# A change to a kernel

A Trainium2 kernel in raw Bass. Each change is traced through the code before it is run; then its result is given, and at the end why.

## The inputs

From the reference program:

~~~python
D_MODEL = 1024
BATCH = 1
SEQ = 512
DEPTH = 1
N_MIXERS = 4
MIX_WIDTH = 256
HEAD_DIM = 64
N_HEADS = 4
NORM_EPS = 1e-6
NEG_INF = -1e30
GDN_CONV = 4
GDN_CHUNK = 64
SG_CHUNK = 128
SG_GROUPS = 4
SG_GROUP_DIM = MIX_WIDTH // SG_GROUPS
RWKV_DECAY_RANK = 64
RWKV_A_RANK = 64
RWKV_GN_EPS = 64e-5
RW_WIDTH = 3 * MIX_WIDTH + RWKV_DECAY_RANK + RWKV_A_RANK
NSA_KV_DIM = HEAD_DIM
NSA_CMP_LEN = 32
NSA_CMP_STRIDE = 16
NSA_CMP_RATIO = NSA_CMP_LEN // NSA_CMP_STRIDE
NSA_CMP_HIDDEN = 64
NSA_SEL_BLOCK = 64
NSA_N_SEL = 8
NSA_FORCE_BONUS = 1e4
NSA_WINDOW = 256
NSA_Q_BLOCK = 128
NSA_SEL_Q_BLOCK = 64
IN_SPLITS = (
    3 * MIX_WIDTH,
    N_HEADS,
    N_HEADS,
    MIX_WIDTH,
    MIX_WIDTH,
    MIX_WIDTH,
    MIX_WIDTH,
    RW_WIDTH,
    MIX_WIDTH,
    MIX_WIDTH,
    6 * NSA_KV_DIM,
    3 * N_HEADS,
    MIX_WIDTH,
    N_MIXERS * D_MODEL,
)
IN_OFFSETS = tuple(sum(IN_SPLITS[: i + 1]) for i in range(len(IN_SPLITS) - 1))
D_IN = sum(IN_SPLITS)
DEPTH_2 = 2
def setup_inputs(seed=0):
    out = dict(first_inputs(seed))
    for name, value in second_inputs(seed + 1).items():
        if name != "x":
            out[name + "_2"] = value
    return out
def setup_inputs(seed=0):
    import zlib
    import numpy as np
    out = dict(_drawn_inputs(seed))
    spreads = {}
    factors = {'sg_ln_gain': 4.47,
     'sg_ln_bias': 8.0,
     'sg_b_s': 3.12,
     'rw_w_up': 5.35,
     'rw_a0': 5.534,
     'rw_k_k': 4.156,
     'rw_k_a': 4.079,
     'rw_gn_bias': 8.0,
     'nsa_cmp_pos': 6.628,
     'norm_mix_g_2': 8.0,
     'norm_mlp_g_2': 2.785,
     'qk_gain_a_2': 8.0,
     'lambda_a_2': 6.512,
     'subln_g_a_2': 8.0,
     'qk_gain_b_2': 8.0,
     'gate_bias_2': 8.0}
    for name, (base, spread) in spreads.items():
        noise = np.random.default_rng([zlib.crc32(name.encode()), seed]).standard_normal(out[name].shape)
        drawn = base * np.exp(spread * noise) if base else spread * noise
        out[name] = jnp.asarray(drawn.astype(out[name].dtype))
    for name, factor in factors.items():
        out[name] = (out[name] * factor).astype(out[name].dtype)
    return out
~~~

## The kernel

This version passes the check below. Parts that the changes do not touch are left out, as marked.

~~~python
# ... lines 1 to 3 stand in the diff
import concourse.mybir as mybir
from concourse.alu_op_type import AluOpType as ALU
ACT = mybir.ActivationFunctionType
F32 = mybir.dt.float32
F32R = mybir.dt.float32r
I32 = mybir.dt.int32
AX_X = mybir.AxisListType.X
P = 128
T = 512
D = 1024
NT = T // P
ND = D // P
H = 4
E = 64
MIX = 256
EPS = 1e-6
NEG = -1e30
QKV0, A0, B0, Z0, U0, V0, SZ0 = 0, 768, 772, 776, 1032, 1288, 1544
RW0, RWZ0, NQ0, NKV0, NG0, NZ0, MERGE0 = 1800, 2696, 2952, 3208, 3592, 3604, 3860
TM_VS, TM_VW, TM_NG, TM_NZ, NS_W = 0, 64, 128, 140, 396
RING = 3
SLOT = 4096
STOP = None
LN_AND_EXP = "natural_log_exp_and_others"
class Signal:
# ... lines 29 to 33 left out
    def one(self):
        self.count += 1
        return self.sem, 1
    def dma(self):
        self.count += 16
        return self.sem, 16
    def at(self, k):
        assert k > 0
        return self.sem, self.base + k
# ... lines 43 to 50 left out
    def all_of_stage(self, k):
        return self.sem, self.base + k
    def all(self):
        return self.sem, self.count
class Stop(Exception):
    pass
def columns(w, lo, n, k0=0, nk=None):
    v = w.rearrange("(k p) c -> p k c", p=P)
    return v[:, k0:(v.shape[1] if nk is None else k0 + nk), lo:lo + n]
# ... lines 60 to 67 stand in the diff
            own = [(columns(a["w_branch"][0, 2 * half + i], c * P, P), (2 * ND + 2 * i) * P) for i in range(2)]
            plan.append((("merge", c, half), gates + own))
    for c in range(2):
        plan.append((("out", c), [(columns(a["w_out"][0], c * 512, 512), 0)]))
    for l in range(2):
# ... lines 73 to 86 left out
        for c in range(2):
            plan.append((("out", l, c), [(columns(a["w_out_2"][l], c * 512, 512), 0)]))
        for r in range(4):
            for c in range(2):
                plan.append((("up", l, 2 * r + c), [(columns(a["w_mlp_up_2"][l], (2 * r + c) * 512, 512), 0)]))
# ... lines 92 to 99 stand in the diff
        self.ring = nc.alloc_sbuf_tensor("weight_ring", [P, RING, SLOT], F32)
        self.lo = nc.alloc_sbuf_tensor_at("weight_ring_lo", [P, RING, SLOT], F32R, offset=at)
        self.hi = None
        self.landed = [Signal(nc, f"weights_landed_{s}") for s in range(RING)]
        self.released = []
        self.plan = weight_plan(arrays)
# ... lines 106 to 114 stand in the diff
        self.next_hi = self.next_lo = 0
        self.need = []
        count = [0] * RING
        for n, (_, parts) in enumerate(self.plan):
            count[n % RING] += 16 * len(parts)
            self.need.append(count[n % RING])
    def take(self, pe, key, width):
        n = self.number[key]
        pe.wait_ge(self.landed[n % RING].sem, self.need[n])
        s = self.ring[:, n % RING, :]
        return s[:, 0:SLOT // width * width].rearrange("p (k c) -> p k c", c=width)
    def piece(self, q):
        m, j = q // PIECES_OF_CHUNK, q % PIECES_OF_CHUNK
        n, width = self.in_parts[m], self.widths[m]
# ... lines 129 to 132 left out
    def split_hi(self, act):
        n, m, (w, hi, _) = self.piece(self.next_hi)
        if self.next_hi % PIECES_OF_CHUNK == 0:
            act.wait_ge(self.landed[n % RING].sem, self.need[n])
# ... lines 137 to 139 left out
        act.activation(hi, w, ACT.Copy).then_inc(self.hi_done, 1)
        self.next_hi += 1
    def split_lo(self, dve):
        n, m, (w, hi, lo) = self.piece(self.next_lo)
        dve.wait_ge(self.hi_done, self.next_lo + 1)
        dve.tensor_tensor(lo, w, hi.bitcast(F32), ALU.subtract).then_inc(self.lo_done, 1)
        self.next_lo += 1
    def pieces_until(self, key, ahead):
        n = self.number[key]
        m = self.in_parts.index(n)
        more = m + 1 < len(self.in_parts) and self.in_parts[m + 1] == n + 1
        return PIECES_OF_CHUNK * (m + 1) + (ahead if more else 0)
    def parts(self, key):
        n = self.number[key]
        m = self.in_parts.index(n)
        width = self.widths[m]
        view = lambda s: s[:, 0:ND * width].rearrange("p (k c) -> p k c", c=width)
        return view(self.hi[self.hi_slot[m]][:]), view(self.lo[:, n % RING, :])
    def wait_parts(self, pe, key, k):
        m = self.in_parts.index(self.number[key])
        if k % (ND // PIECES_OF_CHUNK) == 0:
            pe.wait_ge(self.lo_done, PIECES_OF_CHUNK * m + k * PIECES_OF_CHUNK // ND + 1)
    def release(self, signal):
        self.released.append((signal, signal.count))
    def feed(self, sp):
        limit = len(self.plan) if self.limit is None else self.limit
        while self.loaded < min(limit, len(self.released) + RING):
# ... lines 167 to 172 left out
            for view, offset, *among in self.plan[n][1]:
                _, k, c = view.shape
                if among:
                    dst = self.ring[:, n % RING, 0:k * among[0]].rearrange("p (k c) -> p k c", c=among[0])
                    dst = dst[:, :, offset:offset + c]
                else:
                    dst = self.ring[:, n % RING, offset:offset + k * c].rearrange("p (k c) -> p k c", c=c)
# ... lines 180 to 182 left out
ARENA = 31488
# ... lines 184 to 192 left out
PAR_SPLIT = PAR["c_2"]
# ... lines 194 to 196 left out
        self.scores = Signal(nc, "scores_done")
# ... lines 198 to 204 left out
class Normalisation:
    def __init__(self, kernel, gain, shift, rs, dst, by_class=False):
        self.gain, self.shift, self.rs, self.dst, self.xT, self.by_class = gain, shift, rs, dst, kernel.xT, by_class
        self.scaled, self.shifted = kernel.scaled, kernel.shifted
    def vector(self, dve):
        from_ = (lambda v: v.rearrange("p (m c) -> p c m", c=NT)) if self.by_class else (lambda v: v)
        to = (lambda v: v.rearrange("p (c m) -> p c m", c=NT)) if self.by_class else (lambda v: v)
        for k in range(ND):
            dve.scalar_tensor_tensor(to(self.dst[:, k, :]), from_(self.xT[:, k, :]), self.gain(k), from_(self.rs),
                                     ALU.mult, ALU.mult).then_inc(*self.scaled.one())
    def scalar(self, act):
        if self.shift is not None:
            for k in range(ND):
                act.wait_ge(*self.scaled.at(k + 1))
                act.activation(self.dst[:, k, :], self.dst[:, k, :], ACT.Identity, bias=self.shift(k))\
                   .then_inc(*self.shifted.one())
    def ready(self, k):
# ... lines 222 to 229 stand in the diff
        self.nc, self.a, self.out = nc, arrays, out
        Signal.everyone = []
        self.w = Weights(nc, arrays)
        self.bank = [nc.alloc_psum_tensor(f"bank{b}", [P, 512], F32) for b in range(8)]
# ... lines 234 to 236 left out
        self.hT = sb("hT", [P, ND, T])
        self.ident = sb("ident", [P, P])
        self.ones = sb("ones", [P, P])
        self.par = sb("par", [P, PAR_N])
        at = (nc.sbuf_base + 31) // 32 * 32
        self.arena = sb("arena", [P, ARENA])
        def part(name, shape, offset):
            return nc.alloc_sbuf_tensor_at(name, [P] + shape, F32R, offset=offset)
        self.split_h = [part("h_hi", [ND, T], at + 4 * H_HI_AT), part("h_lo", [ND, T], h_at)]
        self.split_u = [part(f"hidden_{p}", [ND, T], at + 4 * (SPLIT_AT + j * ND * T)) for j, p in
                        enumerate(("hi", "lo"))]
# ... lines 248 to 253 stand in the diff
        self.mm_done = Signal(nc, "mm_done")
        self.evac_act = Signal(nc, "evac_act")
        self.evac_dve = Signal(nc, "evac_dve")
        self.act_order = Signal(nc, "act_order")
        self.dve_order = Signal(nc, "dve_order")
        self.pool_order = Signal(nc, "pool_order")
        self.act_ready = Signal(nc, "act_ready")
        self.dve_ready = Signal(nc, "dve_ready")
        self.pool_ready = Signal(nc, "pool_ready")
        self.stored = Signal(nc, "stored")
        self.moved = Signal(nc, "near_values_moved")
        self.scaled = Signal(nc, "norm_scaled")
        self.shifted = Signal(nc, "norm_shifted")
# ... lines 267 to 274 left out
    def sb(self, name, shape, dt=F32):
# ... lines 276 to 286 left out
    def end_stage(self, name):
# ... lines 288 to 292 left out
                def _(sp):
                    for s in self.w.landed:
                        sp.wait_ge(*s.all())
            raise Stop
    def order(self, eng, signal):
        def seq(ins):
            ins.then_inc(*signal.one())
            eng.wait_ge(*signal.all())
        return seq
    def load(self):
# ... lines 303 to 306 left out
        with nc.Block() as block:
            @block.gpsimd
            def _(pool):
                seq = self.order(pool, self.pool_order)
                pool.memset(self.ones[:], 1.0).then_inc(*self.pool_order.one())
                seq(pool.memset(self.ident[:], 0.0))
                pool.affine_select(out=self.ident[:], in_=self.ident[:], compare_op=ALU.not_equal, fill=1.0,
                                   base=0, pattern=[[-1, P]], channel_multiplier=1).then_inc(*self.pool_ready.one())
# ... lines 315 to 331 left out
            def _(dve):
                for k in range(ND):
                    dve.wait_ge(*self.mm_done.at(k + 1))
                    dve.tensor_copy(self.xT[:, k, :], self.bank[k][:]).then_inc(*self.evac_dve.one())
                dve.wait_ge(*self.mm_done.at(ND + 1))
                dve.tensor_copy(self.par[:], self.bank[0][:, 0:PAR_N]).then_inc(*self.evac_dve.one())
            @block.scalar
            def _(act):
                for name, n in PAR_ROWS:
                    c0 = PAR[name]
                    half, r = (0, c0) if c0 < PAR_SPLIT else (1, c0 - PAR_SPLIT)
# ... lines 343 to 345 left out
                    act.dma_start(rows[r:r + n, half, :], v.rearrange("(r q) -> r q", q=P))\
                       .then_inc(*self.params_landed.dma())
            @block.sync
            def _(sp):
                sp.dma_start(x_tm, a["x"][0].rearrange("(i p) d -> p i d", p=P)).then_inc(*self.x_landed.dma())
                self.w.feed(sp)
        self.top = keep
        self.end_stage("load")
    def rms(self, name, gain, shift=None, by_class=False):
# ... lines 355 to 358 left out
        self.norm = Normalisation(self, gain, shift, rs, self.hT, by_class)
        with nc.Block() as block:
            @block.scalar
            def _(act):
                act.preload_act_table_set(LN_AND_EXP)
                for k in range(ND):
                    if k >= 2:
                        act.wait_ge(*self.mm_done.at(k - 1))
                    act.activation(sq[:, k % 2, :], self.xT[:, k, :], ACT.Square).then_inc(*self.act_ready.one())
# ... lines 368 to 370 left out
                act.activation(rs, rs, ACT.Exp, scale=-0.5).then_inc(*self.act_ready.one())
            @block.tensor
            def _(pe):
                for k in range(ND):
                    pe.wait_ge(*self.act_ready.at(k + 1))
                    pe.matmul(self.bank[0][:], self.ones[:], sq[:, k % 2, :], start=k == 0,
                              stop=k == ND - 1).then_inc(*self.mm_done.one())
            @block.vector
            def _(dve):
                dve.wait_ge(*self.mm_done.at(ND))
                dve.tensor_scalar(rs, self.bank[0][:], 1.0 / D, EPS, ALU.mult, ALU.add)\
                   .then_inc(*self.dve_ready.one())
                if by_class:
                    dve.wait_ge(*self.act_ready.at(ND + 1))
                    self.norm.vector(dve)
            @block.sync
            def _(sp):
# ... lines 388 to 442 stand in the diff
        self.z_gdn = self.take(NT, MIX)
        self.z_rw = self.take(NT, MIX)
        self.qkvT = self.take(6, T + 3)
        self.rwT = self.take(7, T + 1)
# ... lines 447 to 506 stand in the diff
        N = len(units)
        self.row_sum, self.row_max = self.take(N * parts), self.take(N * parts)
        row_max = self.row_max
        NROW = 3 * parts
# ... lines 511 to 524 left out
        with nc.Block() as block:
            @block.tensor
            def _(pe):
                def scores(n, u):
                    for j, part in enumerate(u["parts"]):
# ... lines 530 to 540 left out
                        ins.then_inc(*sig.scores.one())
                def turn(n, u):
                    if u.get("mix"):
                        pe.wait_ge(*sig.mixed.at(mixes[n]))
                    else:
                        pe.wait_ge(*sig.exps.at(n * parts + 1))
# ... lines 547 to 553 left out
                def sums(n, u):
# ... lines 555 to 558 left out
                    lo, hi = u["cols"]
# ... lines 560 to 566 left out
            def _(dve):
# ... lines 568 to 580 left out
                            ins = dve.tensor_tensor_reduce(row(q, m), s, part["table"], 0.125, -3e38,
                                                           ALU.add, ALU.max, row_max[:, q:q + 1])
# ... lines 583 to 585 left out
                def mix(n, u):
                    if u.get("mix"):
                        q = n * parts
                        dve.wait_ge(*sig.exps.at(q + parts))
# ... lines 590 to 598 left out
            def _(act):
                def exps(n, u):
                    act.wait_ge(*sig.maxima.at(n + 1))
                    for j, part in enumerate(u["parts"]):
                        q, m = n * parts + j, part["n"]
                        if q >= NROW:
                            act.wait_ge(*sig.turned.at((q - NROW) // parts + 1))
# ... lines 606 to 608 left out
                def copy(n, u):
# ... lines 610 to 617 left out
            def _(sp):
                self.w.feed(sp)
        self.top = keep
        self.end_stage(name)
    def sparse_attention(self):
        nc, a = self.nc, self.a
        NC = T // 16 - 1
        keep = self.top
        self.y_nsa = self.take(NT, MIX)
# ... lines 627 to 647 stand in the diff
                    act.wait_ge(*self.mm_done.at(j + 2))
                    act.activation(hidden[0:E, j, :], self.bank[1 + j][0:E, 0:NC], ACT.Gelu_apprx_tanh)\
# ... lines 650 to 683 stand in the diff
            def _(sp):
                self.w.feed(sp)
        self.top = o
        self.end_stage("nsa_compress")
        SLOPES = [2.0 ** (-8.0 * (h + 1) / H) for h in range(H)]
# ... lines 689 to 691 left out
        cmp = self.take(NT, H, NC)
        seen = self.take(NT, NC)
        gsum = self.take(H)
        with nc.Block() as block:
            @block.gpsimd
            def _(pool):
                pool.iota(dist, [[-1, T]], base=3 * P, channel_multiplier=1, allow_small_or_imprecise_dtypes=True)\
                    .then_inc(*self.pool_ready.one())
                pool.iota(seen, [[P, NT], [-16, NC]], base=-31, channel_multiplier=1,
                          allow_small_or_imprecise_dtypes=True).then_inc(*self.pool_ready.one())
                seq = seqs(pool, self.pool_order)
                pool.wait_ge(*self.dve_ready.at(1))
                pool.affine_select(out=sel, in_=sel, compare_op=ALU.is_ge, fill=NEG, base=3 * P,
                                   pattern=[[0, H], [-1, T]], channel_multiplier=1).then_inc(*self.pool_order.one())
# ... lines 706 to 714 left out
            def _(dve):
                dve.wait_ge(*self.pool_ready.at(2))
                for h in range(H):
# ... lines 718 to 721 left out
                    dve.tensor_scalar(cmp[:, :, h, :], seen, s, None, ALU.mult).then_inc(*self.dve_order.one())
                dve.wait_ge(*self.dve_order.all())
                dve.tensor_scalar(seen, seen, 0.0, None, ALU.is_ge).then_inc(*self.dve_ready.one())
            @block.sync
            def _(sp):
                self.w.feed(sp)
        self.end_stage("nsa_tables")
        units, groups = [], []
# ... lines 730 to 748 stand in the diff
                        units[-1]["mix"] = lambda dve, seq, q, rows, i=i: dve.tensor_tensor(
                            rows[0], rows[0], seen[:, i, :], ALU.mult)
                    q += 1
                def take_out(dve, seq, bank, i=i, kind=kind, g=g):
# ... lines 753 to 758 left out
                    by = gsum.unsqueeze(2).broadcast_to([P, H, E])
                    if kind == 0:
                        return dve.tensor_tensor(y, sums, by, ALU.mult)
                    part = self.scratch[:, 0:MIX].rearrange("p (h e) -> p h e", h=H)
# ... lines 763 to 771 left out
        self.top = keep + NT * MIX
# ... lines 773 to 806 left out
            def _(pool):
                pool.wait_ge(*self.params_landed.all_of_stage(48))
                pool.affine_select(out=w_rows, in_=w_rows, compare_op=ALU.is_ge, fill=0.0, base=0,
                                   pattern=[[0, H], [-1, P]], channel_multiplier=1)\
                    .then_inc(*self.pool_ready.one())
# ... lines 812 to 862 left out
            def _(sp):
                self.w.feed(sp)
        self.top = keep
        self.end_stage("sg")
    def mixer_preparation(self):
        nc, a = self.nc, self.a
        CH = 64
        self.top = self.after_mixer_inputs
# ... lines 871 to 886 left out
        qkvT, rwT = self.qkvT, self.rwT
        landed = self.params_landed
# ... lines 889 to 996 left out
            def _(sp):
                self.w.feed(sp)
        self.top = keep
        self.end_stage("prep")
    def recurrence(self, kind, take, bank, square):
        a = self.a
        gdn = kind == "gdn"
        CH = 64
# ... lines 1005 to 1010 left out
        first = 3 if gdn else 1
# ... lines 1012 to 1020 left out
        S, Sd = take(MIX), take(MIX)
# ... lines 1022 to 1043 left out
        landed = self.params_landed
# ... lines 1045 to 1266 left out
        def vector(dve):
# ... lines 1268 to 1276 left out
            for i in range(NT):
# ... lines 1278 to 1374 left out
                for c in range(2):
                    ps = slice(c * CH, (c + 1) * CH)
# ... lines 1377 to 1379 left out
                    by = dec[0:E, :].rearrange("e (h c) -> e h c", c=2)[:, :, c].unsqueeze(2)\
# ... lines 1381 to 1408 left out
    def recurrences(self):
# ... lines 1410 to 1412 left out
        blocks = [self.hT[:, j, :] for j in range(ND)] + [ring[:, 512 * j:512 * j + 512] for j in range(20)]
        squares = [ring[:, 10240 + 1024 * j:10240 + 1024 * (j + 1)].rearrange("p (i c) -> p i c", c=MIX)
                   for j in range(2)]
        def take(*dims):
            if dims == (H, P) and blocks:
                return blocks.pop().rearrange("p (h t) -> p h t", h=H)
            return self.take(*dims)
# ... lines 1420 to 1423 left out
            while running:
                running = [g for g in running if next(g, "end") != "end"]
        with nc.Block() as block:
            @block.tensor
            def _(pe):
# ... lines 1429 to 1434 stand in the diff
                side_by_side(2, dve)
        self.top = keep
        self.end_stage("rwkv")
    def split_products(self, name, tiles, inputs, norm=None):
        nc = self.nc
        NB = 8
# ... lines 1441 to 1443 left out
        for t, tile in enumerate(tiles):
            K = tile.get("K", 0)
# ... lines 1446 to 1448 left out
        chunks = {}
# ... lines 1450 to 1461 left out
        last = [n + 1 == len(pieces) or pieces[n + 1][0] > t for n, (t, _, _) in enumerate(pieces)]
        done_with = [n + 1 for n in range(len(pieces)) if last[n]]
        def emptied(t):
            which = tiles[t]["by"]
            return (self.evac_act if which == "act" else self.evac_dve).at(sum(x["by"] == which
                                                                               for x in tiles[:t + 1]))
        def empty(eng, seq, which, done, t):
            tile = tiles[t]
            if tile["by"] == which:
                eng.wait_ge(*pe_done.at(done_with[t]))
                for other in tile.get("needs", ()):
                    eng.wait_ge(*emptied(other))
                tile["empty"](eng, seq, self.bank[t % NB][:]).then_inc(*done.one())
# ... lines 1475 to 1483 left out
                        for key, width in tiles[t].get("takes", ()) if k0 == 0 else ():
# ... lines 1485 to 1526 left out
                    for _ in range(tile.get("frees", 0) if last[n] else 0):
                        self.w.release(pe_done)
            @block.sync
            def _(sp):
                self.w.feed(sp)
        self.end_stage(name)
    def by_k(self, src, parts, n=ND):
        return [(src[:, k, :], parts[0][:, k, :], parts[1][:, k, :]) for k in range(n)]
    def gated_sum(self, name, mixT, plan, inputs, norm=None):
        tiles = []
# ... lines 1537 to 1539 left out
        for c in range(ND):
            for j, (chunk, frees, gate_weights, branch, bias) in enumerate(plan(c)):
                buf = len(readers) % 2
                g, b = len(tiles), len(tiles) + 1
                tiles.append(dict(
                    by="act", weights=gate_weights, K=ND, x=self.split_h, needs=readers[-2:-1],
                    takes=[(chunk, P)] if chunk else [],
                    empty=lambda e, seq, ps, buf=buf, bias=bias: e.activation(
# ... lines 1548 to 1553 left out
                tiles.append(dict(by="dve", needs=[g] + ([b - 2] if j else []), empty=add,
                                  frees=int(frees), **branch))
# ... lines 1556 to 1558 left out
    def merge(self):
# ... lines 1560 to 1562 left out
        def plan(c):
            branches = []
            for i in range(4):
                key, j = ("merge", c, i // 2), i % 2
                branches.append((key if j == 0 else None, j == 1,
                                 lambda ch, key=key, j=j: ch[key][:, j * ND:(j + 1) * ND, :],
                                 dict(weights=lambda ch, key=key, j=j: ch[key][:, 2 * ND + 2 * j:2 * ND + 2 * j + 2, :],
                                      K=2, x=[part[:, 2 * i:2 * i + 2, :] for part in y]), 0.0))
# ... lines 1571 to 1577 left out
        tiles = []
# ... lines 1579 to 1588 left out
                tiles[-1]["takes"] = [(k_, 512)]
            if c % 4 == 3:
                tiles[-1]["frees"] = 1
# ... lines 1592 to 1610 left out
        place, above = self.take(1), self.take(3)
        dist_i = self.nc_dist
        landed = self.params_landed
# ... lines 1614 to 1700 left out
            def _(sp):
                self.w.feed(sp)
        self.top = keep
# ... lines 1704 to 1714 left out
            def _(act):
                if l == 0:
                    for k in range(ND):
                        act.activation(self.xT[:, k, :], self.hT[:, k, :], ACT.Copy).then_inc(*self.evac_act.one())
# ... lines 1719 to 1721 left out
                def copy(c):
                    dve.wait_ge(*self.mm_done.at(c + 1))
                    if c >= 2:
                        dve.wait_ge(*self.pe_ready.at(c - 1))
                    dve.tensor_copy(row[0:1, c % 2, :], self.bank[c % 2][0:1, :]).then_inc(*self.evac_dve.one())
# ... lines 1727 to 1768 left out
            def _(sp):
                self.w.feed(sp)
        self.top = keep
        self.end_stage(f"mod{l}")
    def queries_keys(self, name, chunks, norm=None):
        width = 512
        nc = self.nc
        keep = self.top
        G, NC_ = width // E, width // P
# ... lines 1778 to 1785 left out
        squared, summed, rooted, normed, emptied = (self.act_ready, self.dve_ready, self.act_order, self.evac_dve,
                                                    self.evac_act)
        h, h_first, h_split = self.split_h, self.shifted, self.pool_ready
# ... lines 1789 to 1893 left out
            def _(sp):
                self.w.feed(sp)
        self.top = keep
        self.end_stage(name)
    def values(self, name, chunks, moves=None):
        nc = self.nc
        NB = 8
        units = [(c, i) for c in range(len(chunks)) for i in range(NT)]
        h = self.split_h
        by_act = [i % 2 for _, i in units]
        def emptied(n):
            which = by_act[n]
            return (self.evac_act if which else self.evac_dve).at(sum(x == which for x in by_act[:n + 1]))
# ... lines 1907 to 2038 left out
            def _(sp):
                self.w.feed(sp)
        self.top = keep
# ... lines 2042 to 2138 left out
            def _(sp):
                self.w.feed(sp)
        self.top = keep
# ... lines 2142 to 2160 left out
        self.top = keep
        self.rms(f"rms_mlp{l}", lambda k: self.gain_f[:, k:k + 1], mod(3))
        self.mlp(l, mod(5))
        self.top = keep
# ... lines 2165 to 2170 left out
        tiles = [(r, way, c) for r in range(4) for way in ("up", "down") for c in range(ND)]
        N = len(tiles)
        NB = 8
# ... lines 2174 to 2251 left out
            def _(sp):
                self.w.feed(sp)
# ... lines 2254 to 2259 left out
            def _(pe):
                for n in range(8):
                    i, half = n // 2, n % 2
                    for k in range(4):
                        ins = pe.transpose(self.bank[n][:, k * P:(k + 1) * P],
                                           self.xT[:, 4 * half + k, i * P:(i + 1) * P], self.ident[:])
                    ins.then_inc(*self.mm_done.one())
            @block.vector
            def _(dve):
                for n in range(8):
                    dve.wait_ge(*self.mm_done.at(n + 1))
                    dve.tensor_copy(y[:, n // 2, n % 2 * 512:n % 2 * 512 + 512], self.bank[n][:])\
                       .then_inc(*self.evac_dve.one())
            @block.sync
            def _(sp):
                for i in range(NT):
                    sp.wait_ge(*self.evac_dve.at(2 * i + 2))
                    sp.dma_start(self.out[0].rearrange("(m c) d -> c m d", c=NT)[i], y[:, i, :]).then_inc(*self.stored.dma())
                sp.wait_ge(*self.stored.all())
# ... lines 2279 to 2290 left out
        self.top = self.after_ys
        self.merge()
        self.top = 0
# ... lines 2294 to 2324 left out
~~~

## The check

Each version is built for the chip and then run in the instruction-level simulator with its race detector on. The run must end, and the outputs must be finite and agree with the reference within bounds. A version can fail by a data race, a semaphore race, a deadlock, NaN or inf, wrong values, a read of memory that it has not written, or a refusal by the build. The simulator fills memory that was never written with NaN and refuses most reads of bytes that still belong to an earlier tile.

## Change 1, to the kernel above

~~~diff
--- before.py
+++ after.py
@@ -1,3 +1,4 @@
+import itertools
 import math
 import numpy as np
 import concourse.bass as bass
@@ -60,8 +61,11 @@
 def weight_plan(a):
     plan = []
     w = a["w_in"][0]
-    for lo, hi in P1_CHUNKS:
-        plan.append((("p1", lo), [(columns(w, lo, hi - lo), 0)]))
+    for name, ranges in P1_CHUNKS.items():
+        width, parts = p1_width(name), []
+        for lo, hi in ranges:
+            parts.append((columns(w, lo, hi - lo), sum(v.shape[-1] for v, *_ in parts), width))
+        plan.append((("p1", name), parts))
     for c in range(ND):
         for half in range(2):
             gates = [(columns(w, MERGE0 + (2 * half + i) * D + c * P, P), i * ND * P) for i in range(2)]
@@ -92,8 +96,12 @@
             for c in range(2):
                 plan.append((("down", l, r, c), [(columns(a["w_mlp_down_2"][l], c * 512, 512, r * ND, ND), 0)]))
     return plan
-P1_CHUNKS = [(0, 384), (384, 768), (768, 1032), (1032, 1544), (1544, 1800), (1800, 2312), (2312, 2696),
-             (2696, 2952), (2952, 3464), (3464, 3860)]
+KS0, VS0, KW0 = NKV0 + 2 * E, NKV0 + 3 * E, NKV0 + 4 * E
+P1_CHUNKS = {"qkv": [(QKV0, QKV0 + 512)], "qkv_nq": [(QKV0 + 512, A0), (NQ0, NKV0)], "rw": [(RW0, RW0 + 512)],
+             "rw_cmp": [(RW0 + 512, RWZ0), (NKV0, KS0)], "uv": [(U0, SZ0)], "zz": [(SZ0, RW0), (RWZ0, NQ0)],
+             "ab": [(A0, U0), (VS0, KW0)], "keys": [(KS0, VS0), (KW0, MERGE0)]}
+def p1_width(name):
+    return sum(hi - lo for lo, hi in P1_CHUNKS[name])
 class Weights:
     def __init__(self, nc, arrays):
         at = (nc.sbuf_base + 31) // 32 * 32
@@ -106,9 +114,13 @@
         self.loaded = 0
         self.limit = len(P1_CHUNKS)
         self.number = {key: n for n, (key, _) in enumerate(self.plan)}
-        self.in_parts = [n for n, (key, _) in enumerate(self.plan) if key[0] in ("a", "b")]
-        self.widths = [256 if self.plan[n][0][::2] == ("b", 3) else 512 for n in self.in_parts]
-        self.hi_slot = [m % (len(self.in_parts) // 2) % 2 for m in range(len(self.in_parts))]
+        self.in_parts = [n for n, (key, _) in enumerate(self.plan) if key[0] in ("p1", "a", "b")]
+        def width(key):
+            return p1_width(key[1]) if key[0] == "p1" else 256 if key[::2] == ("b", 3) else 512
+        self.widths = [width(self.plan[n][0]) for n in self.in_parts]
+        n1 = len(P1_CHUNKS)
+        per_layer = (len(self.in_parts) - n1) // 2
+        self.hi_slot = [2 + m % 2 if m < n1 else (m - n1) % per_layer % 2 for m in range(len(self.in_parts))]
         self.before = [max([j for j in range(m) if self.hi_slot[j] == self.hi_slot[m]], default=None)
                        for m in range(len(self.in_parts))]
         self.hi_done, self.lo_done = nc.alloc_semaphore("chunk_hi_done"), nc.alloc_semaphore("chunk_lo_done")
@@ -222,8 +234,12 @@
         return (self.scaled if self.shift is None else self.shifted).at(k + 1)
     def first_part(self, act, hi, k):
         act.wait_ge(*self.scaled.at(k + 1))
+        if self.shift is None:
+            return act.activation(hi, self.dst[:, k, :], ACT.Copy)
         return act.activation(hi, self.dst[:, k, :], ACT.Identity, bias=self.shift(k))
     def second_part(self, dve, hi, lo, k):
+        if self.shift is None:
+            return dve.tensor_tensor(lo, self.dst[:, k, :], hi.bitcast(F32), ALU.subtract)
         return dve.scalar_tensor_tensor(lo, self.dst[:, k, :], self.shift(k), hi.bitcast(F32), ALU.add, ALU.subtract)
 class Kernel:
     def __init__(self, nc, arrays, out):
@@ -248,6 +264,8 @@
         self.split_w = [part(f"weights_{p}", [2, ND, P], at + 4 * (SPLIT_AT + 2 * ND * T + j * 2 * ND * P))
                         for j, p in enumerate(("hi", "lo"))]
         self.w.hi = [part(f"chunk_hi_{j}", [SLOT], at + 4 * (CHUNKS_AT + (1 - j) * SLOT)) for j in range(2)]
+        self.first_hi = part("first_h_hi", [ND, T], at)
+        self.w.hi += [part(f"first_chunk_hi_{j}", [SLOT], at + 4 * (ARENA - (2 - j) * SLOT)) for j in range(2)]
         self.top = 0
         self.params_landed = Signal(nc, "params_landed")
         self.x_landed = Signal(nc, "x_landed")
@@ -388,55 +406,8 @@
                 self.w.feed(sp)
         self.top = keep
         self.end_stage(name)
-    def products(self, name, tiles, norm=None):
+    def first_projection(self):
         nc = self.nc
-        NB = 8
-        def emptied(t):
-            which = tiles[t]["by"]
-            return which, sum(x["by"] == which for x in tiles[:t + 1])
-        with nc.Block() as block:
-            @block.tensor
-            def _(pe):
-                chunks = {}
-                for t, tile in enumerate(tiles):
-                    for key, width in tile.get("takes", ()):
-                        chunks[key] = self.w.take(pe, key, width)
-                    if t >= NB:
-                        which, n = emptied(t - NB)
-                        pe.wait_ge(*(self.evac_act if which == "act" else self.evac_dve).at(n))
-                    pairs = tile["pairs"](chunks)
-                    m = tile["shape"]
-                    for j, (lhsT, rhs) in enumerate(pairs):
-                        if norm is not None and t == 0:
-                            pe.wait_ge(*norm.ready(j))
-                        ins = pe.matmul(self.bank[t % NB][0:m[0], 0:m[1]], lhsT, rhs, start=j == 0,
-                                        stop=j == len(pairs) - 1)
-                    ins.then_inc(*self.mm_done.one())
-                    for _ in range(tile.get("frees", 0)):
-                        self.w.release(self.mm_done)
-            def empty(eng, which, done, order):
-                if norm is not None:
-                    (norm.scalar if which == "act" else norm.vector)(eng)
-                seq = self.order(eng, order)
-                for t, tile in enumerate(tiles):
-                    if tile["by"] == which:
-                        eng.wait_ge(*self.mm_done.at(t + 1))
-                        for other in tile.get("needs", ()):
-                            by, n = emptied(other)
-                            eng.wait_ge(*(self.evac_act if by == "act" else self.evac_dve).at(n))
-                        m = tile["shape"]
-                        tile["empty"](eng, seq, self.bank[t % NB][0:m[0], 0:m[1]]).then_inc(*done.one())
-            @block.scalar
-            def _(act):
-                empty(act, "act", self.evac_act, self.act_order)
-            @block.vector
-            def _(dve):
-                empty(dve, "dve", self.evac_dve, self.dve_order)
-            @block.sync
-            def _(sp):
-                self.w.feed(sp)
-        self.end_stage(name)
-    def first_projection(self):
         self.ysT = self.take(8, T)
         self.after_ys = self.top
         self.ab = self.take(NT, 8)
@@ -447,60 +418,115 @@
         self.after_mixer_inputs = self.top
         self.sg = self.take(NT, 3 * MIX)
         self.ns = self.take(NT, NS_W)
-        self.nsa_qT = self.take(H, T)
-        self.nsa_kvT = self.take(4, T)
-        hT = self.hT
+        self.nsa_qT = self.take(2, T)
+        self.nsa_kT = self.take(2, T)
+        self.nsa_cmpT = self.take(T)
+        assert self.top <= ARENA - 2 * SLOT
+        NB = 8
+        h, h_first, h_split, norm = (self.first_hi, self.split_h[1]), self.shifted, self.pool_ready, self.norm
+        features = {"qkv": [self.qkvT[:, c, 3:] for c in range(4)],
+                    "qkv_nq": [self.qkvT[:, 4 + c, 3:] for c in range(2)] + [self.nsa_qT[:, f, :] for f in range(2)],
+                    "rw": [self.rwT[:, c, 1:] for c in range(4)],
+                    "rw_cmp": [self.rwT[:, 4 + c, 1:] for c in range(3)] + [self.nsa_cmpT],
+                    "keys": [self.nsa_kT[:, 0, :]]}
         tiles = []
-        def fm(key, width, lo, m, dst, **more):
-            tiles.append(dict(by="dve", shape=(m, T), pairs=lambda ch: [
-                (ch[key][:, k, lo:lo + m], hT[:, k, :]) for k in range(ND)],
-                empty=lambda e, seq, ps: e.tensor_copy(dst, ps), **more))
-        def tmaj(key, lo, n, i, empty, by="act", **more):
-            tiles.append(dict(by=by, shape=(P, n), pairs=lambda ch: [
-                (hT[:, k, i * P:(i + 1) * P], ch[key][:, k, lo:lo + n]) for k in range(ND)], empty=empty, **more))
-        def func(f, dst):
-            return lambda e, seq, ps: e.activation(dst, ps, f)
-        def copy(dst):
-            return lambda e, seq, ps: e.tensor_copy(dst, ps)
-        for lo, hi in P1_CHUNKS:
-            key, width = ("p1", lo), hi - lo
-            first = len(tiles)
-            if lo < A0:
-                for c in range(lo // P, hi // P):
-                    fm(key, width, c * P - lo, P, self.qkvT[:, c, 3:])
-            elif lo == A0:
-                for i in range(NT):
-                    tmaj(key, 0, 8, i, copy(self.ab[:, i, :]), by="dve")
-                    tmaj(key, 8, MIX, i, func(ACT.Silu, self.z_gdn[:, i, :]))
-            elif lo == U0:
-                for i in range(NT):
-                    tmaj(key, 0, 512, i, func(ACT.Gelu_apprx_tanh, self.sg[:, i, 0:512]))
-            elif lo == SZ0:
-                for i in range(NT):
-                    tmaj(key, 0, MIX, i, func(ACT.Silu, self.sg[:, i, 512:768]))
-            elif lo in (RW0, RW0 + 512):
-                for c in range((lo - RW0) // P, (hi - RW0) // P):
-                    fm(key, width, RW0 + c * P - lo, P, self.rwT[:, c, 1:])
-            elif lo == RWZ0:
-                for i in range(NT):
-                    tmaj(key, 0, MIX, i, func(ACT.Silu, self.z_rw[:, i, :]))
-            elif lo == NQ0:
-                for h in range(H):
-                    fm(key, width, h * E, E, self.nsa_qT[0:E, h, :])
-                for j in range(3):
-                    fm(key, width, MIX + j * E, E, self.nsa_kvT[0:E, j, :])
-                for i in range(NT):
-                    tmaj(key, MIX + 3 * E, E, i, copy(self.ns[:, i, TM_VS:TM_VS + E]), by="dve")
-            else:
-                fm(key, width, 0, E, self.nsa_kvT[0:E, 3, :])
-                for i in range(NT):
-                    tmaj(key, E, E, i, copy(self.ns[:, i, TM_VW:TM_VW + E]), by="dve")
-                    tmaj(key, 2 * E, 12, i, func(ACT.Sigmoid, self.ns[:, i, TM_NG:TM_NG + 12]))
-                for i in range(NT):
-                    tmaj(key, 2 * E + 12, MIX, i, func(ACT.Silu, self.ns[:, i, TM_NZ:TM_NZ + MIX]))
-            tiles[first]["takes"] = [(key, width)]
-            tiles[-1]["frees"] = 1
-        self.products("p1", tiles, self.norm)
+        for name in P1_CHUNKS:
+            of_features = len(features.get(name, ()))
+            tiles += [(name, "features", c, c * P, P) for c in range(of_features)]
+            if p1_width(name) > of_features * P:
+                lo = of_features * P
+                tiles += [(name, "tokens", i, lo, p1_width(name) - lo) for i in range(NT)]
+        by_dve = list(itertools.accumulate(kind == "features" or name in ("ab", "keys") for name, kind, *_ in tiles))
+        by_act = list(itertools.accumulate(kind == "tokens" for _, kind, *_ in tiles))
+        last = [t + 1 == len(tiles) or tiles[t + 1][0] != tiles[t][0] for t in range(len(tiles))]
+        place = [sum(x[0] == tile[0] for x in tiles[:t]) for t, tile in enumerate(tiles)]
+        with nc.Block() as block:
+            @block.tensor
+            def _(pe):
+                for t, (name, kind, i, lo, n) in enumerate(tiles):
+                    key = ("p1", name)
+                    w = self.w.parts(key)
+                    if t >= NB:
+                        if by_dve[t - NB]:
+                            pe.wait_ge(*self.evac_dve.at(by_dve[t - NB]))
+                        if by_act[t - NB]:
+                            pe.wait_ge(*self.evac_act.at(by_act[t - NB]))
+                    out = self.bank[t % NB]
+                    for k in range(ND):
+                        if t == 0:
+                            pe.wait_ge(*h_split.at(k + 1))
+                        if place[t] == 0:
+                            self.w.wait_parts(pe, key, k)
+                        for a_, b_ in ((0, 0), (1, 0), (0, 1)):
+                            x, y = h[a_][:, k, :], w[b_][:, k, lo:lo + n]
+                            if kind == "features":
+                                ins = pe.matmul(out[:], y, x, start=k + a_ + b_ == 0, stop=k == ND - 1 and b_ == 1)
+                            else:
+                                ins = pe.matmul(out[:, 0:n], x[:, i * P:(i + 1) * P], y, start=k + a_ + b_ == 0,
+                                                stop=k == ND - 1 and b_ == 1)
+                    ins.then_inc(*self.mm_done.one())
+                    if last[t]:
+                        self.w.release(self.mm_done)
+            @block.scalar
+            def _(act):
+                while self.w.next_hi < self.w.pieces_until(("p1", "qkv"), 0):
+                    self.w.split_hi(act)
+                for k in range(ND):
+                    norm.first_part(act, h[0][:, k, :], k).then_inc(*h_first.one())
+                for t, (name, kind, i, lo, n) in enumerate(tiles):
+                    if self.w.next_hi < self.w.pieces_until(("p1", name), place[t] + 1):
+                        self.w.split_hi(act)
+                    if kind == "features":
+                        continue
+                    act.wait_ge(*self.mm_done.at(t + 1))
+                    if name in ("ab", "keys"):
+                        act.wait_ge(*self.evac_dve.at(by_dve[t]))
+                    out = self.bank[t % NB]
+                    if name == "uv":
+                        act.activation(self.sg[:, i, 0:512], out[:], ACT.Gelu_apprx_tanh).then_inc(*self.evac_act.one())
+                    elif name == "zz":
+                        act.activation(self.sg[:, i, 512:], out[:, 0:MIX], ACT.Silu).then_inc(*self.act_order.one())
+                        act.activation(self.z_rw[:, i, :], out[:, MIX:], ACT.Silu).then_inc(*self.evac_act.one())
+                    elif name == "ab":
+                        act.activation(self.z_gdn[:, i, :], out[:, 8:8 + MIX], ACT.Silu).then_inc(*self.evac_act.one())
+                    else:
+                        act.activation(self.ns[:, i, TM_NZ:TM_NZ + MIX], out[:, E + 12:n], ACT.Silu)\
+                           .then_inc(*self.evac_act.one())
+                for t, (name, kind, i, lo, n) in enumerate(tiles):
+                    if name == "keys" and kind == "tokens":
+                        act.activation(self.ns[:, i, TM_NG:TM_NG + 12], self.bank[t % NB][:, E:E + 12], ACT.Sigmoid)\
+                           .then_inc(*self.act_order.one())
+            @block.vector
+            def _(dve):
+                norm.vector(dve)
+                while self.w.next_lo < self.w.pieces_until(("p1", "qkv"), 0):
+                    self.w.split_lo(dve)
+                for k in range(ND):
+                    dve.wait_ge(*h_first.at(k + 1))
+                    norm.second_part(dve, h[0][:, k, :], h[1][:, k, :], k).then_inc(*h_split.one())
+                for t, (name, kind, i, lo, n) in enumerate(tiles):
+                    if self.w.next_lo < self.w.pieces_until(("p1", name), place[t] + 1):
+                        self.w.split_lo(dve)
+                    out = self.bank[t % NB]
+                    if kind == "features":
+                        dve.wait_ge(*self.mm_done.at(t + 1))
+                        dve.tensor_copy(features[name][i], out[:]).then_inc(*self.evac_dve.one())
+                    elif name == "ab":
+                        dve.wait_ge(*self.mm_done.at(t + 1))
+                        dve.tensor_copy(self.ab[:, i, :], out[:, 0:8]).then_inc(*self.dve_order.one())
+                        dve.tensor_copy(self.ns[:, i, TM_VS:TM_VS + E], out[:, 8 + MIX:n]).then_inc(*self.evac_dve.one())
+                    elif name == "keys":
+                        dve.wait_ge(*self.mm_done.at(t + 1))
+                        dve.tensor_copy(self.ns[:, i, TM_VW:TM_VW + E], out[:, 0:E]).then_inc(*self.evac_dve.one())
+            @block.sync
+            def _(sp):
+                self.w.feed(sp)
+                keys = [t for t, tile in enumerate(tiles) if tile[:2] == ("keys", "features")][0]
+                sp.wait_ge(*self.evac_dve.at(by_dve[keys]))
+                sp.dma_start(self.nsa_kT[0:E, 1, :], self.nsa_kT[E:P, 0, :]).then_inc(*self.moved.dma())
+                sp.dma_start(self.nsa_kT[E:P, 1, :], self.nsa_kT[0:E, 0, :]).then_inc(*self.moved.dma())
+                sp.wait_ge(*self.moved.all())
+        self.end_stage("p1")
     def attention(self, name, units, groups, parts=1):
         nc = self.nc
         keep = self.top
@@ -627,21 +653,21 @@
         kcT = self.take(NC)
         vc = self.take(E)
         o = self.top
-        w1 = self.take(2, 32, E)
+        w1 = self.take(32, E)
         w2 = self.take(2, E)
-        pos_rows = self.take(E)
+        pos_rows = self.take(2, E)
         posT = self.take(2, 32)
-        blocks = self.take(2, 32, NC)
+        blocks = self.take(32, NC)
         hidden = self.take(2, NC)
-        kvT = self.nsa_kvT
+        half = lambda j: slice(j * E, (j + 1) * E)
         landed, seqs = self.params_landed, self.order
         with nc.Block() as block:
             @block.scalar
             def _(act):
-                act.dma_start(pos_rows[0:E, :], a["nsa_cmp_pos"][0].rearrange("j p e -> (j p) e"))\
-                   .then_inc(*landed.dma())
                 for j in range(2):
-                    act.dma_start(w1[0:E, j], a["nsa_cmp_w1"][0, j].rearrange("(p e) h -> e p h", e=E))\
+                    act.dma_start(pos_rows[0:E, j, :], a["nsa_cmp_pos"][0].rearrange("j p e -> (j p) e"))\
+                       .then_inc(*landed.dma())
+                    act.dma_start(w1[half(j)], a["nsa_cmp_w1"][0, j].rearrange("(p e) h -> e p h", e=E))\
                        .then_inc(*landed.dma())
                     act.dma_start(w2[0:E, j], a["nsa_cmp_w2"][0, j]).then_inc(*landed.dma())
                 for j in range(2):
@@ -650,34 +676,36 @@
                        .then_inc(*self.act_ready.one())
             @block.tensor
             def _(pe):
-                pe.wait_ge(*landed.all_of_stage(16 * 5))
-                pe.transpose(self.bank[0][0:E, 0:E], pos_rows[0:E, :], self.ident[0:E, 0:E])\
+                pe.wait_ge(*landed.all_of_stage(16 * 6))
+                pe.transpose(self.bank[0][:, 0:E], pos_rows[0:E].rearrange("p j e -> p (j e)"), self.ident[0:E, 0:E])\
                   .then_inc(*self.mm_done.one())
+                pe.wait_ge(*self.dve_ready.at(4))
+                for p in range(32):
+                    for j in range(2):
+                        ins = pe.matmul(self.bank[1 + j][0:E, 0:NC], w1[half(j), p, :], blocks[half(j), p, :],
+                                        start=p == 0, stop=p == 31)
+                        if p == 31:
+                            ins.then_inc(*self.mm_done.one())
+                pe.wait_ge(*self.act_ready.at(2))
                 for j in range(2):
-                    pe.wait_ge(*self.dve_ready.at(2 * j + 2))
-                    for p in range(32):
-                        ins = pe.matmul(self.bank[1 + j][0:E, 0:NC], w1[0:E, j, p, :], blocks[0:E, j, p, :],
-                                        start=p == 0, stop=p == 31)
-                    ins.then_inc(*self.mm_done.one())
-                pe.wait_ge(*self.act_ready.at(2))
-                pe.matmul(self.bank[3][0:E, 0:NC], w2[0:E, 0, :], hidden[0:E, 0, :], start=True, stop=True)\
-                  .then_inc(*self.mm_done.one())
+                    ins = pe.matmul(self.bank[3][half(j), 0:NC], w2[0:E, 0, :], hidden[0:E, 0, :], start=True, stop=True)
+                ins.then_inc(*self.mm_done.one())
                 pe.matmul(self.bank[4][0:NC, 0:E], hidden[0:E, 1, :], w2[0:E, 1, :], start=True, stop=True)\
                   .then_inc(*self.mm_done.one())
             @block.vector
             def _(dve):
                 seq = seqs(dve, self.dve_order)
                 dve.wait_ge(*self.mm_done.at(1))
-                seq(dve.tensor_copy(posT[0:E], self.bank[0][0:E, 0:E].rearrange("p (j q) -> p j q", j=2)))
+                seq(dve.tensor_copy(posT, self.bank[0][:, 0:E].rearrange("p (j q) -> p j q", j=2)))
                 for j in range(2):
-                    x = kvT[0:E, j, :].rearrange("e (n p) -> e p n", p=16)
-                    for half in range(2):
-                        ps = slice(16 * half, 16 * half + 16)
-                        dve.tensor_tensor(blocks[0:E, j, ps, :], x[:, :, half:half + NC],
-                                          posT[0:E, j, ps].unsqueeze(2).broadcast_to([E, 16, NC]), ALU.add)\
+                    x = self.nsa_cmpT[half(j)].rearrange("e (n p) -> e p n", p=16)
+                    for end in range(2):
+                        ps = slice(16 * end, 16 * end + 16)
+                        dve.tensor_tensor(blocks[half(j), ps, :], x[:, :, end:end + NC],
+                                          posT[half(j), j, ps].unsqueeze(2).broadcast_to([E, 16, NC]), ALU.add)\
                            .then_inc(*self.dve_ready.one())
                 dve.wait_ge(*self.mm_done.at(4))
-                dve.tensor_copy(kcT[0:E, :], self.bank[3][0:E, 0:NC]).then_inc(*self.dve_order.one())
+                dve.tensor_copy(kcT, self.bank[3][:, 0:NC]).then_inc(*self.dve_order.one())
                 dve.wait_ge(*self.mm_done.at(5))
                 dve.tensor_copy(vc[0:NC, :], self.bank[4][0:NC, 0:E]).then_inc(*self.dve_order.one())
             @block.sync
@@ -730,19 +758,20 @@
         part_of = {}
         q = 0
         for i in range(NT):
-            qs = [self.nsa_qT[0:E, h, i * P:(i + 1) * P] for h in range(H)]
+            qs = [self.nsa_qT[half(h % 2), h // 2, i * P:(i + 1) * P] for h in range(H)]
             kinds = [(0, 0, None), (1, 0, TM_VS), (2, max(0, i - 2), TM_VW)]
             for kind, b0, vcol in kinds:
                 g = len(groups)
                 part_of[g] = q
                 for h in range(H):
                     if kind == 0:
-                        part = dict(scores=[(qs[h], kcT[0:E, :])], n=NC, table=cmp[:, i, h, :])
+                        part = dict(scores=[(qs[h], kcT[half(h % 2), :])], n=NC, table=cmp[:, i, h, :])
                         values = [vc[0:NC, :]]
                     else:
                         nk = (i + 1 - b0) * P
                         table = sel[:, h, T - nk:] if kind == 1 else win[:, h, 3 * P - nk:]
-                        part = dict(scores=[(qs[h], kvT[0:E, 1 + kind, b0 * P:(i + 1) * P])], n=nk, table=table)
+                        keys = self.nsa_kT[half(h % 2), (h + kind - 1) % 2, b0 * P:(i + 1) * P]
+                        part = dict(scores=[(qs[h], keys)], n=nk, table=table)
                         values = [self.ns[:, b, vcol:vcol + E] for b in range(b0, i + 1)]
                     units.append(dict(parts=[part], values=values, cols=(h * E, (h + 1) * E), group=g))
                     if kind == 0:
@@ -1429,6 +1458,7 @@
                 side_by_side(0, pe)
             @block.scalar
             def _(act):
+                act.preload_act_table_set(LN_AND_EXP)
                 side_by_side(1, act)
             @block.vector
             def _(dve):
~~~

### Trace

1. Hunks, in order.
 - `import itertools`.
 - `weight_plan`: eight named p1 chunks, each from one or two column ranges, placed with a row width.
 - `P1_CHUNKS` becomes a dict, plus `p1_width`.
 - `Weights`: p1 chunks join `in_parts`; new `widths` and `hi_slot` 2/3 for them.
 - `Normalisation`: `shift is None` branches.
 - `Kernel`: `first_hi` at arena column 0, two `first_chunk_hi` at the arena's end.
 - `products` goes; `first_projection` becomes a split F32R product with its own four queues and two SBUF moves.
 - NSA compression: partition halves, 6 parameter DMAs, interleaved matmuls into banks 1 and 2.
 - Scores read half-partition queries and keys.
 - `preload_act_table_set` in the recurrence block.

2. Widths. qkv 512. qkv_nq 768-512=256, plus 256, is 512. rw 512. rw_cmp 2696-2312=384, plus 3336-3208=128, is 512. uv 512. zz 256+256. ab 264+64=328. keys 64+396=460. All are at most 512, so ND*width fits SLOT=4096. The second range's offset is the sum of earlier shapes: 384 for rw_cmp, 264 for ab. `need` adds 16 per part, 32 for two ranges, one DMA per part as in the loop of `feed`.

3. Column meaning. The ab tile has n=328: 0:8 to `ab`, 8:264 to `z_gdn`, 264:328 to VS. The keys tile has one feature tile (ks, kw) in columns 0:128, then lo=128, n=332: VW 0:64, gates 64:76, NZ 76:332. That is 256 columns, matching `E + 12:n`. Both zz halves are 256. No column is misplaced.

4. Arena space. ysT 4096, ab 32, z_gdn and z_rw 2048, qkvT 6*515=3090, rwT 7*513=3591: 12857. sg 3072, ns 1584, qT 1024, kT 1024, cmpT 512: 20073. The assertion limit is 31488-8192=23296. `first_chunk_hi` covers 23296..31487, disjoint. `first_hi` covers 0..4095, exactly ysT if the top is 0 at entry, and no line of this stage writes ysT.

5. Does `first_hi` overlap `rs`, which `norm.vector` still reads in this stage? ScalarE's `first_part(k)` waits only `self.scaled.at(k + 1)`, so hi[0] may be written while VectorE computes k=1 with `self.rs`. Were `rs` at arena columns 0..511 or 1024..1535, that would be unordered. The lines allocating `sq` and `rs` (355 to 358) are left out. `self.top = keep` shows that something there is taken from the arena, but not which buffer. This stays open as the main risk.

6. Tiles: 4 each for seven chunks, then 5 for keys, 33 in all, t=0..32. Assume four pieces per chunk (the constant is not printed). Before t=0, pieces 0..3 are split. At t=0 the test is 4 < 4+1, so piece 4 is split, and by t=3 pieces 4..7 are done. At t=4 piece 8 (chunk 2, hi slot 2) must follow the PE's release of chunk 0, mm_done 4; the PE reaches it without needing that piece. Its ring data landed initially. Chunk 3's load needs release 0, chunk 4's needs release 1, and both precede their splits. For keys, the next plan entry is merge, `more` is false, and nothing is split beyond. No cycle appears.

7. Lo parts overwrite the raw ring slot in place: `split_lo` reads w and writes lo, same elements. Reload follows release by mm_done, after the last PE read. ScalarE's read of w precedes `hi_done`, which `split_lo` waits for. Ordered.

8. PE counts. `by_dve` counts features plus ab and keys tokens; VectorE increments evac_dve once for each. `by_act` counts tokens; ScalarE increments evac_act once each. The middle trip t=8 waits evac_dve 1. t=24 (ab) reuses bank 0 of t=16 (uv): evac_act 1. t=32 reuses bank 0 of t=24: evac_dve and evac_act both. `at(k)` is never called with 0, since the zero case is skipped by `if`.

9. Bank sharing of ScalarE and VectorE on ab and keys: `act.wait_ge(*self.evac_dve.at(by_dve[t]))` puts ScalarE after VectorE. The late Sigmoid loop reads banks 5, 6, 7, 0 for t=29..32. No tile follows, and each bank's VectorE read was already awaited. In zz the first activation increments only act_order; the Trainium skill calls the ScalarE queue strict FIFO, and the second activation carries evac_act, so the first's bank read is covered.

10. Split of h. VectorE scales into hT, ScalarE writes hi, then VectorE waits `h_first.at(k + 1)` and writes lo over hT[k] in place (`split_h[1]` at `h_at`). The PE waits `h_split.at(k+1)` on t=0. Start is true only at k=a=b=0; stop at k=7, b=1. The three products give hi*hi, lo*hi, hi*lo. Values hold.

11. Moves. SP waits evac_dve of the keys feature tile, then copies the two halves crosswise and waits the full 32. Plane 0 is ks low, kw high; plane 1 is kw low, ks high. Kind 1: h=0 takes low plane 0 = ks; h=1 high plane 1 = ks. Kind 2: h=0 low plane 1 = kw; h=1 high plane 0 = kw. Query and key start on the same partitions every time, and head h is at half h%2 of plane h//2.

12. Compression. Six DMAs match `16 * 6`. The transpose of [64,128] gives [128,64], and `posT[half(j), j, ps]` reads the right pair. VectorE operands of j=1 all start at partition 64, so no quadrant mismatch. mm_done runs 1, then 2 and 3 from p=31, 4 and 5, matching j+2, 4 and 5. The two row tiles write banks 1 and 2, distinct, as the Trainium skill's PSUM page demands of row tiles. Bank 3's two writes share a row tile and use different quadrants, so their `start` flags do not clear each other. `kcT` is then filled on all 128 partitions before either half is read.

13. Attention scores now alternate row tiles by head. Their bank choice is in lines left out, and no printed line shows two heads in one bank at once. The table preload changes no data, and Exp belongs to that set.

14. Weighing. Every printed count and layout closes. The riskiest new access is ScalarE's write of `first_h_hi` at arena column 0 beside reads of `rs`; no printed line puts `rs` there, and none closes it. If it fails, a data race in the first projection is expected. A pass is slightly favoured.

Verdict before the run: it passes the check (chance of passing: 57 in 100).

### Result

The version passed the check. It also gave the right result on a Trainium2 chip.

## Why change 1 passed

A near version failed with a data race:

~~~text
PsumBankConflict: PSUM bank conflict (core 0): Activation READ(bank0) and the earlier DVE READ(bank0) both use PSUM bank 0, partitions 0-31, and nothing orders them: the earlier instruction is DVE instruction #73 and engine Activation is only synchronized with DVE instructions through #70.
Prior Instruction I-1319 : DVE TensorCopy out=[dt.float32@arena_set+15929:[[31488, 128], [1, 64]]] in=[dt.float32@bank0_set+264:[[512, 128], [1, 64]]]  update:S[evac_dve]++1
[cut]
~~~

From that version to this one:

~~~diff
--- before.py
+++ after.py
@@ -480,4 +480,6 @@
                         continue
                     act.wait_ge(*self.mm_done.at(t + 1))
+                    if name in ("ab", "keys"):
+                        act.wait_ge(*self.evac_dve.at(by_dve[t]))
                     out = self.bank[t % NB]
                     if name == "uv":
~~~

An "ab" or "keys" token tile is emptied by two engines from one PSUM bank. For "ab", VectorE copies `out[:, 0:8]` and `out[:, 8 + MIX:n]` while ScalarE reads `out[:, 8:8 + MIX]`. Both engines wait for the same `mm_done`, so without another wait their reads can overlap. The columns are disjoint, but the Trainium skill's PSUM page counts reads against reads on one bank and quadrant as a collision. That rule decides the case, and the message applies it.

The near version lacked `act.wait_ge(*self.evac_dve.at(by_dve[t]))`. The message names a VectorE copy from bank 0, column 264, to arena column 15929. That is `ns` column 0 of the first "ab" token tile, t=24. The Activation reader is likely the Silu into `z_gdn`.

In this version ScalarE waits for the last VectorE read of the tile, since `evac_dve` rides on the second "ab" copy and on the only "keys" copy. The late Sigmoid loop runs after those waits, and no matmul of this stage refills its banks. The kernel before the change gave each engine its own tile and bank there.

The trace in hindsight. Step 9 decided it: it quotes the wait that the near version lacks and also covers the late Sigmoid reads. The sums of steps 2, 4, 6, 8 and 12 recount: 33 tiles, 20073 columns against 23296, six DMAs. Arena column 15929 in the message is 12857 + 3072, so the arena top was 0 at entry, which step 4 had assumed. The place of `rs` in step 5 rested on left-out lines; the pass shows that the checker found no race there, without showing where `rs` lies. Step 6 assumed four pieces per chunk, and step 13 left the score banks open on unprinted lines; the checker found no fault in either.

To carry over. When a change merges column ranges so that ScalarE and VectorE both empty one PSUM tile, check that one engine waits for the other's last access to that bank, even if both only read and their columns are disjoint.
